# A change to a kernel

A Trainium2 kernel in raw Bass. Each change is traced through the code before it is run; then its result is given, and at the end why.

## The inputs

From the reference program:

~~~python
D_MODEL = 1024
BATCH = 1
SEQ = 512
DEPTH = 1
DEC_BATCH = 1
DEC_SEQ = 256
PAST_LEN = 128
MIX_W = D_MODEL
ATT_W = MIX_W // 2
ATT_HEADS = 4
ATT_V_DIM = ATT_W // ATT_HEADS
ATT_QK_DIM = ATT_V_DIM // 2
ROT_DIM = ATT_QK_DIM // 4
ROPE_THETA = 500000.0
Q_BLOCK = 128
M_W = MIX_W - ATT_W
M_HEADS = 4
M_HEAD_DIM = M_W // M_HEADS
M_CHUNK = 128
CONV_K = 5
N_GATES = 4 * M_HEADS
SPLITS = (ATT_W, ATT_W, ATT_W, M_W, M_W, M_W, M_W, N_GATES)
PROJ_W = sum(SPLITS)
SPLIT_AT = tuple(sum(SPLITS[:j + 1]) for j in range(len(SPLITS) - 1))
PEER_HEADS = 8
PEER_QDIM = 256
PEER_HALF = PEER_QDIM // 2
N_KEYS = 128
N_EXPERTS = N_KEYS * N_KEYS
PEER_TOPK = 16
PEER_BLOCK = 128
PLE_DIM = 256
EPS = 1e-6
kernel_name = "hymba_diffattn_mlstm_peer_encoder"
_drawn_inputs = setup_inputs
def setup_inputs(seed: int = 0) -> dict:
    key = jax.random.key(seed)
    ks = jax.random.split(key, 24)
    f32 = jnp.float32
    nrm = lambda k, shape, scale: jax.random.normal(k, shape, f32) * scale
    gain = lambda k, shape: 1.0 + 0.02 * jax.random.normal(k, shape, f32)
    f_bias = jnp.linspace(3.0, 6.0, M_HEADS, dtype=f32)
    zb = jnp.zeros((M_HEADS,), f32)
    gate_off = jnp.stack([zb, f_bias, zb, f_bias])
    gate_bias = (0.1 * jax.random.normal(ks[6], (DEPTH, 4, M_HEADS), f32) + gate_off).reshape(DEPTH, N_GATES)
    return {
        "x_prompt": nrm(ks[0], (BATCH, SEQ, D_MODEL), 1.0),
        "x_sample": nrm(ks[1], (DEC_BATCH, DEC_SEQ, D_MODEL), 1.0),
        "p_prompt": nrm(ks[2], (DEPTH, BATCH, SEQ, PLE_DIM), 1.0),
        "p_sample": nrm(ks[3], (DEPTH, DEC_BATCH, DEC_SEQ, PLE_DIM), 1.0),
        "norm_mix": gain(ks[4], (DEPTH, D_MODEL)),
        "w_in": nrm(ks[5], (DEPTH, D_MODEL, PROJ_W), D_MODEL ** -0.5),
        "gate_bias": gate_bias,
        "conv_qk": nrm(ks[7], (DEPTH, CONV_K, 2 * M_W), CONV_K ** -0.5),
        "lambda_qk": nrm(ks[8], (DEPTH, 4, ATT_QK_DIM), 0.1),
        "attn_gain": gain(ks[9], (DEPTH, ATT_V_DIM)),
        "mlstm_gain": gain(ks[10], (DEPTH, M_W)),
        "w_out": nrm(ks[11], (DEPTH, MIX_W, D_MODEL), MIX_W ** -0.5),
        "norm_ffn": gain(ks[12], (DEPTH, D_MODEL)),
        "peer_wq": nrm(ks[13], (DEPTH, D_MODEL, PEER_HEADS * PEER_QDIM), D_MODEL ** -0.5),
        "peer_subkeys": nrm(ks[14], (DEPTH, PEER_HEADS, 2, N_KEYS, PEER_HALF), PEER_HALF ** -0.5),
        "peer_u": nrm(ks[15], (DEPTH, N_EXPERTS, D_MODEL), D_MODEL ** -0.5),
        "peer_v": nrm(ks[16], (DEPTH, N_EXPERTS, D_MODEL), PEER_HEADS ** -0.5),
        "norm_ple": gain(ks[17], (DEPTH, D_MODEL)),
        "ple_w_gate": nrm(ks[18], (DEPTH, D_MODEL, D_MODEL), D_MODEL ** -0.5),
        "ple_w_proj": nrm(ks[19], (DEPTH, PLE_DIM, D_MODEL), PLE_DIM ** -0.5),
        "norm_final": gain(ks[20], (D_MODEL,)),
    }
def setup_inputs(seed=0):
    import zlib
    import numpy as np
    out = dict(_drawn_inputs(seed))
    spreads = {}
    factors = {'attn_gain': 9.719,
     'mlstm_gain': 8.529,
     'norm_ffn': 9.068,
     'norm_ple': 64.0,
     'norm_final': 8.674}
    for name, (base, spread) in spreads.items():
        noise = np.random.default_rng([zlib.crc32(name.encode()), seed]).standard_normal(out[name].shape)
        drawn = base * np.exp(spread * noise) if base else spread * noise
        out[name] = __import__('jax').numpy.asarray(drawn.astype(out[name].dtype))
    for name, factor in factors.items():
        out[name] = (out[name] * factor).astype(out[name].dtype)
    return out
~~~

## The kernel

This version passes the check below. Parts that the changes do not touch are left out, as marked.

~~~python
from contextlib import ExitStack
import concourse.bass as bass
from concourse import mybir
ALU = mybir.AluOpType
ACT = mybir.ActivationFunctionType
AX = mybir.AxisListType
F32 = mybir.dt.float32
U32 = mybir.dt.uint32
BF16 = mybir.dt.bfloat16
P = 128
D = 1024
DC = D // P
NT = 6
TOK = NT * P
SEQS = [(0, 4), (4, 2)]
H = 4
HALF = 8
QK = 64
NGATE = 16
PH = 8
K16 = 16
NSLOT = PH * K16
EPS = 1e-6
LAM_INIT = 0.2
NEG = -3.0e38
NK = 128
TU = 8
HALF_T = TOK // 2
GRP = 4
NGRP = NK // GRP
U_FIRST = 2
TOPK_STEPS = 48 + 2 + 25 + 10 + 1 + 2
TABLE_STEPS = 5
BLOCKS = [("mq", 1536), ("mk", 2048), ("mv", 2560), ("mo", 3072), ("aq", 0), ("ak", 512), ("av", 1024)]
GATE0 = 3584
NIN = len(BLOCKS)
def hymba_layer(nc, x_a, x_b, pT_a, pT_b, norm_mix, w_in, gate_w, gate_b, conv_w, lambda_qk, attn_gain,
                mlstm_gain, w_out, norm_ffn, peer_wq, subkeysT, uT, peer_v, norm_ple,
                ple_w_gate, ple_w_proj, norm_final, rope, y_a, y_b):
    ctx = ExitStack()
    with ctx:
        def sb(name, shape, dt=F32):
            return ctx.enter_context(nc.sbuf_tensor(name, shape, dt))
        def sem(name):
            return ctx.enter_context(nc.semaphore(name))
        WORDS = 48300
        arena = sb("arena", [P, WORDS])
        def view(at, *dims):
            n = 1
            for d in dims:
                n *= d
            assert at + n <= WORDS, (at, dims)
            v = arena[:, at:at + n]
            if len(dims) == 2:
                return v.rearrange("p (a b) -> p a b", a=dims[0])
            if len(dims) == 3:
                return v.rearrange("p (a b c) -> p a b c", a=dims[0], b=dims[1])
            return v
        X = view(0, NT, D)
        HT_AT = NT * D
        hT = view(HT_AT, DC, TOK)
        catT = hT
        W_AT = HT_AT + DC * TOK
        W = view(W_AT, 2, DC, 512)
        FREE = W_AT + 2 * DC * 512
# ... lines 66 to 102 left out
        G_AT = R1 + 6 * D
        gst = view(G_AT, NK, P)
        X_AT = G_AT + NK * P
# ... lines 106 to 108 left out
        S_AT = X_AT + DC * TOK
        now = view(S_AT, 2 * PH * P)
        cand = view(S_AT + 2048, PH, K16 * K16)
        onehot = view(S_AT + 4096, NSLOT, K16)
        hn2 = view(S_AT, 2, D)
        junk2 = view(S_AT + 2 * D, D)
        wbc2 = view(S_AT + 3 * D, D)
        O_AT = S_AT + 6144
        obf = arena[:, O_AT:O_AT + 4096].bitcast(BF16)
        oh = [obf[:, i * 4096:(i + 1) * 4096].rearrange("p (t a n) -> p t a n", t=TU, a=4) for i in range(2)]
        gst_a = view(O_AT + 4096, 2, TOK)
        subk = view(O_AT, 2 * PH, P)
        qT = view(O_AT + 2048, 2, TOK)
        sst = view(O_AT + 3584, 2, NT, P)
        assert O_AT + 4096 + 2 * TOK <= WORDS
        vf = view(G_AT, 2, GRP, D)
# ... lines 125 to 136 left out
        spos = [0]
        def tiny(*dims, dt=F32):
            n = 1
            for d in dims:
# ... lines 141 to 179 left out
        kp = [0]
        def peer_tiny(*dims, dt=F32):
            n = 1
            for d in dims:
                n *= d
            v = pk[:, kp[0]:kp[0] + n]
            kp[0] += n
            assert kp[0] <= 2800
            if dt != F32:
                v = v.bitcast(dt)
            if len(dims) == 2:
                v = v.rearrange("p (a b) -> p a b", a=dims[0])
            elif len(dims) == 3:
                v = v.rearrange("p (a b c) -> p a b c", a=dims[0], b=dims[1])
            return v
        def pk_bf16(*dims):
            n = 1
            for d in dims:
                n *= d
            v = peer_tiny(n // 2).bitcast(BF16)
            return v.rearrange("p (a b) -> p a b", a=dims[0]) if len(dims) == 2 else v
        topv = peer_tiny(PH, 2, K16)
        topi = peer_tiny(PH, 2, K16, dt=U32)
        topf = peer_tiny(PH, 2, K16)
        bestv = peer_tiny(PH, K16)
        bestc = peer_tiny(PH, K16, dt=U32)
        rank_u = peer_tiny(NSLOT, dt=U32)
        rank = peer_tiny(NSLOT)
        e1 = peer_tiny(NSLOT)
        e2 = peer_tiny(NSLOT)
        gate = peer_tiny(NSLOT)
        eT = pk_bf16(5, P)
        rest = peer_tiny(2, P)
        iota_f = peer_tiny(NK)
        iota_b = pk_bf16(NK)
        gsum = peer_tiny(PH)
        iota16 = peer_tiny(K16)
        ps = ctx.enter_context(nc.psum_tensor("ps", [P, 8, 512], F32))
        x_ready = [sem(f"x_ready{t}") for t in range(NT)]
        w_ready = [sem(f"w_ready{i}") for i in range(2)]
        lam_ready = sem("lam_ready")
# ... lines 221 to 223 left out
        mk = sem("mk")
        N = {k: {e: sem(f"{k}_{e}") for e in ("ssq", "var", "rstd", "hn", "trans", "hT")}
# ... lines 226 to 252 left out
        gelu_done = sem("gelu_done")
        ga_out = [sem("ga_out0"), sem("ga_out1")]
        chosen, tab_trans, tab_done, gate_ready = sem("chosen"), sem("tab_trans"), sem("tab_done"), sem("gate_ready")
        oh_ready = sem("oh_ready")
        g_mm, g_evac = sem("g_mm"), sem("g_evac")
        g_out = sem("g_out")
        x_done, weighed, table_step = sem("x_done"), sem("weighed"), sem("table_step")
        held = {e: sem(f"held_{e}") for e in ("dve", "pool", "act")}
        v_ready = [sem("v_ready0"), sem("v_ready1")]
        ga_ready = [sem("ga_ready0"), sem("ga_ready1")]
        vh_done = sem("vh_done")
        vl_done = sem("vl_done")
        act_done = sem("act_done")
# ... lines 266 to 271 left out
        def seq_of(t):
            return SEQS[0] if t < 4 else SEQS[1]
        def x_rows(t):
            src = x_a if t < 4 else x_b
            r = (t - seq_of(t)[0]) * P
            return src[r:r + P, :]
        def row_of(w):
            return w.rearrange("(a n) -> a n", a=1).to_broadcast([P, D])
        scr_s = nc.dram_tensor("scr_scores", (NT, P, 2 * PH, P), F32, kind="Internal").ap()
        scr_a = nc.dram_tensor("scr_gelu", (NK, P, TOK), F32, kind="Internal").ap()
        scr_g = nc.dram_tensor("scr_gates", (NK, P, TOK), F32, kind="Internal").ap()
        v_rows = peer_v.rearrange("(a b) d -> a b d", b=NK)
        def wait_for(eng, signal, value):
            eng.wait_ge(signal, value)
            if not isinstance(value, int):
                eng.sem_inc(held[{nc.vector.engine: "dve", nc.gpsimd.engine: "pool", nc.scalar.engine: "act"}[eng.engine]], 1)
# ... lines 288 to 292 left out
        PROJ_ENDS = (8, 16, 22, 28, 34, 40, 46)
        def block_read(n):
            if n < NIN:
                return proj_done, PROJ_ENDS[n]
            if n < PQ0:
                return out_done, NT * (n - NIN + 1)
            return pq_done, 4 * (n - PQ0 + 1)
        w_blocks += [ple_w_gate[:, 512 * i:512 * i + 512] for i in range(2)]
        @block.sync
        def _(sp):
            def load_block(n):
                if 2 <= n < PG0:
                    sp.wait_ge(*block_read(n - 2))
                sp.dma_start(W[:, n % 2], w_blocks[n].rearrange("(c p) n -> p c n", p=P)).then_inc(w_ready[n % 2], 16)
# ... lines 307 to 333 left out
            with sp.Fori(0, NK // 4) as i:
                for k in range(4):
                    sp.wait_ge(u_split, i * 4 + k + 1)
                    sp.dma_start(uf[:, k], uT[bass.ds(i * 4 + k, 1)].rearrange("o p n -> (o p) n")).then_inc(u_ready[k], 16)
            sp.wait_ge(g_out, 16 * NT + 16)
            for b in range(2):
                sp.wait_ge(ga_out[b], 16 * NK // 2 + 16)
            sp.wait_ge(up_done, NK + 2)
            with sp.Fori(0, NGRP // 2) as i:
                for b in range(2):
                    k2 = i * (2 * GRP) + b * GRP
                    sp.wait_ge(vl_done, k2 + GRP)
                    sp.dma_start(vf[:, b], v_rows[:, bass.ds(k2, GRP), :]).then_inc(v_ready[b], 16)
                    sp.wait_ge(act_done, k2 + GRP)
                    sp.dma_start(af[:, b], scr_a[bass.ds(k2, GRP)].rearrange("k p n -> p k n")).then_inc(ga_ready[b], 16)
                    sp.dma_start(gf[:, b], scr_g[bass.ds(k2, GRP)].rearrange("k p n -> p k n")).then_inc(ga_ready[b], 16)
            sp.wait_ge(x_done, 1)
            sp.dma_start(wbc2, row_of(norm_ple)).then_inc(wbc_ready, 16)
            sp.dma_start(pT[:, :, 0:512], pT_a.rearrange("(c p) n -> p c n", p=P)).then_inc(ple_ready, 16)
# ... lines 353 to 366 left out
        def _(pool):
            g = nc.gpsimd
            g.memset(ident[:], 0.0).then_inc(mk, 1)
            g.iota(iota16, pattern=[[1, K16]], base=0, channel_multiplier=0,
                   allow_small_or_imprecise_dtypes=True).then_inc(mk, 1)
            g.iota(iota_f, pattern=[[1, NK]], base=0, channel_multiplier=0,
                   allow_small_or_imprecise_dtypes=True).then_inc(mk, 1)
            pool.wait_ge(mk, 3)
            g.tensor_copy(iota_b, iota_f).then_inc(mk, 1)
            g.affine_select(out=ident[:], in_=ident[:], compare_op=ALU.not_equal, fill=1.0, base=0,
                            pattern=[[-1, P]], channel_multiplier=1).then_inc(made, 1)
            g.memset(preA[:, :, 0:2], 0.0).then_inc(made, 1)
            g.memset(preA[:, :, 514:516], 0.0).then_inc(made, 1)
            g.memset(preB[:, :, 0:2], 0.0).then_inc(made, 1)
            g.memset(preB[:, :, 258:260], 0.0).then_inc(made, 1)
            g.memset(vm[:, :, :, P:P + 1], 1.0).then_inc(made, 1)
            pool.wait_ge(N["mix"]["hn"], NT)
            g.memset(sel, 0.0).then_inc(mk, 1)
            pool.wait_ge(mk, 5)
            for i in range(2 * H):
                row = 32 * (i // H) + i % H
                g.affine_select(out=sel[:, i], in_=sel[:, i], compare_op=ALU.not_equal, fill=-1.0,
                                base=-row, pattern=[[0, P]], channel_multiplier=1).then_inc(made, 1)
            for h in range(H):
                for j in range(NT):
                    for d in range(2):
                        pool.wait_ge(w_exp, 2 * NT * h + 2 * j + d + 1)
                        t0, n = seq_of(j)
                        o = (j - t0) * P
# ... lines 396 to 399 left out
            for q in range(2 * PH):
                pool.wait_ge(ps_copied, q + 1)
                pool.dma_start(scr_s[:, :, q].rearrange("t p n -> p t n"), sst[:, q % 2]).then_inc(score_out[q % 2], 16)
            pool.sem_inc(u_split, 4)
            with pool.Fori(0, NK // 4) as i:
                for k in range(4):
                    n = i * 4 + k
                    wait_for(pool, u_ready[k], i * 16 + 16)
                    wait_for(pool, up_done, n + 1)
                    src = uf[:, k].rearrange("p (c n) -> p c n", c=DC)
                    g.tensor_copy(uh[k % 2], src).then_inc(uh_done, 1)
                    wait_for(pool, uh_done, n + 1)
                    g.tensor_tensor(ul[k % 2], src, uh[k % 2], ALU.subtract).then_inc(u_split, 1)
            pool.sem_inc(vl_done, 2 * GRP)
            with pool.Fori(0, NGRP // 2) as i:
                for b in range(2):
                    for k in range(GRP):
                        n = i * (2 * GRP) + b * GRP + k
                        wait_for(pool, vh_done, n + 1)
                        g.tensor_tensor(vbf[:, b, 1, k], vf[:, b, k], vbf[:, b, 0, k], ALU.subtract).then_inc(vl_done, 1)
        @block.tensor
        def _(pe):
            def norm_transposes(k):
                for t in range(NT):
                    pe.wait_ge(N[k]["hn"], t + 1)
                    for half in range(2):
                        n = 2 * t + half
                        if n >= 2:
                            pe.wait_ge(N[k]["hT"], n - 1)
                        src = (hn if k == "mix" else hn2)[:, t % 2]
                        for c in range(4):
                            mm = nc.tensor.transpose(ps[:, half, c * P:(c + 1) * P],
                                                     src[:, (4 * half + c) * P:(4 * half + c + 1) * P], ident[:])
                        mm.then_inc(N[k]["trans"], 1)
            def contract(out, lhs, rhs, n=DC):
                for c in range(n):
                    mm = nc.tensor.matmul(out, lhs(c), rhs(c), start=(c == 0), stop=(c == n - 1))
                return mm
# ... lines 438 to 447 left out
            def bank_free(g):
                if g < 4:
                    pe.wait_ge(gates_copied, 4)
                else:
                    pe.wait_ge(proj_copied, g - 3)
            def qk_transposes(u):
                pe.wait_ge(rope_done, u + 1)
                if u >= 2:
                    pe.wait_ge(qk_copied, u - 1)
                for c in range(4):
                    mm = nc.tensor.transpose(ps[:, 6 + u % 2, c * P:(c + 1) * P], stg[:, u % 2, c * P:(c + 1) * P], ident[:])
                mm.then_inc(qk_trans, 1)
# ... lines 460 to 524 left out
            def scores_of(m):
                h, t = divmod(m, NT)
                t0, nt = seq_of(t)
                if m >= 2:
                    pe.wait_ge(prob_exp, 2 * (m - 1))
                for c in range(2):
                    mm = nc.tensor.matmul(ps[:, 2 * (m % 2) + c, 0:nt * P], aT[QK * c:QK * c + QK, h, t * P:(t + 1) * P],
                                          aT[QK * c:QK * c + QK, H + h, t0 * P:(t0 + nt) * P], start=True, stop=True)
                mm.then_inc(sc_done, 1)
            def turn(m):
                nt = seq_of(m % NT)[1]
                pe.wait_ge(comb_done, m + 1)
                if m >= 2:
                    pe.wait_ge(combT_done, m - 1)
                for c in range(nt):
                    mm = nc.tensor.transpose(ps[:, 4 + m % 2, c * P:(c + 1) * P], comb[:, m % 2, c * P:(c + 1) * P], ident[:])
                mm.then_inc(ctr_done, 1)
            def values(m):
                h, t = divmod(m, NT)
                t0, nt = seq_of(t)
                pe.wait_ge(combT_done, m + 1)
                if m >= 2:
                    pe.wait_ge(att_done, m - 1)
                contract(ps[:, 6 + m % 2, 0:P], lambda c: combT[:, m % 2, c * P:(c + 1) * P],
                         lambda c: av[:, t0 + c, h * P:(h + 1) * P], nt).then_inc(att_mm, 1)
            pe.wait_ge(num_used, NT * H)
            pe.wait_ge(ws_ready, NT * H)
            MU = NT * H
# ... lines 553 to 592 left out
                def score(q):
                    pe.wait_ge(pq_copied, q + 1)
                    if q >= 1:
                        pe.wait_ge(ps_copied, q)
                    for t in range(NT):
                        mm = nc.tensor.matmul(ps[:, 6 + t // 4, (t % 4) * P:(t % 4 + 1) * P], qT[:, q % 2, t * P:(t + 1) * P],
                                              subk[:, q, :], start=True, stop=True)
                    mm.then_inc(ps_done, 1)
# ... lines 601 to 605 left out
            def up(n, k):
                pe.wait_ge(u_split, n + 5)
                pe.wait_ge(gelu_done, n + 1)
                for c in range(DC):
                    for w, x in ((uh, xh), (uh, xl), (ul, xh)):
                        for b in range(2):
                            mm = nc.tensor.matmul(ps[:, 2 * (k % 2) + b, 0:HALF_T], w[k % 2][:, c, :],
                                                  x[:, c, b * HALF_T:(b + 1) * HALF_T],
                                                  start=(c == 0 and w is uh and x is xh),
                                                  stop=(c == DC - 1 and w is ul))
                mm.then_inc(up_done, 1)
            def gate_matrices(n, k):
                pe.wait_ge(oh_ready, n + 1)
                pe.wait_ge(g_evac, n + 1)
                for i in range(TU):
                    for part in range(3):
                        mm = nc.tensor.matmul(ps[:, 4 + 2 * (k % 2) + i // 4, (i % 4) * P:(i % 4 + 1) * P],
                                              oh[k % 2][:, i, 0, :], oh[k % 2][:, i, 1 + part, :],
                                              start=(part == 0), stop=(part == 2))
                mm.then_inc(g_mm, 1)
            def turn_tables(t):
                pe.wait_ge(gate_ready, t + 1)
                for i, e in enumerate((e1, e2, gate)):
                    mm = nc.tensor.transpose(ps[:, 4, i * P:(i + 1) * P], e, ident[:])
                mm.then_inc(tab_trans, 1)
# ... lines 631 to 634 left out
            with pe.Fori(0, NT) as t:
                pe.wait_ge(g_evac, t * 16 + 2)
                turn_tables(t)
                with pe.Fori(0, P // TU // 4) as i:
# ... lines 639 to 641 left out
            with pe.Fori(U_FIRST + 4 * NT, NK // 4) as i:
                for k in range(4):
                    up(i * 4 + k, k)
            pe.wait_ge(gelu_done, NK + 2)
            pe.wait_ge(g_evac, NT * 16 + 2)
            pe.sem_inc(dn_done, 4 * NT)
            with pe.Fori(0, NGRP // 2) as i:
                for b in range(2):
                    pe.wait_ge(vl_done, i * (2 * GRP) + (b * GRP + 3 * GRP))
                    pe.wait_ge(act_done, i * (2 * GRP) + (b * GRP + 3 * GRP))
                    for o in range(2 * NT):
# ... lines 653 to 660 left out
                        mm.then_inc(dn_done, 1)
            pe.wait_ge(x_done, 1)
            norm_transposes("ple")
            pe.wait_ge(N["ple"]["hT"], 2 * NT)
# ... lines 665 to 676 left out
        def _(act):
            a = nc.scalar
            def norm(k):
                for t in range(NT):
                    if k == "mix":
                        act.wait_ge(x_ready[t], 16)
                    j = junk if k == "mix" else junk2
                    if t >= 1:
                        act.wait_ge(N[k]["ssq"], t)
                    a.activation(j, X[:, t], ACT.Square, accum_out=ssq[:, t:t + 1]).then_inc(N[k]["ssq"], 1)
                act.wait_ge(N[k]["var"], 1)
                a.activation(rstd, var, ACT.Sqrt).then_inc(N[k]["rstd"], 1)
            def norm_copies(k):
                for n in range(2 * NT):
                    t, half = divmod(n, 2)
                    act.wait_ge(N[k]["trans"], n + 1)
                    a.activation(hT[:, 4 * half:4 * half + 4, t * P:(t + 1) * P],
                                 ps[:, half, :].rearrange("p (c n) -> p c n", c=4), ACT.Copy).then_inc(N[k]["hT"], 1)
            norm("mix")
            norm_copies("mix")
            def qk_copy(u):
                act.wait_ge(qk_trans, u + 1)
                t, part = u % NT, u // NT
                a.activation(aT[:, H * part:H * part + H, t * P:(t + 1) * P],
                             ps[:, 6 + u % 2, :].rearrange("p (c n) -> p c n", c=4), ACT.Copy).then_inc(qk_copied, 1)
# ... lines 702 to 761 left out
            MU = NT * H
            def exps(m):
                nt = seq_of(m % NT)[1]
                act.wait_ge(nm_done, m + 1)
                if m >= 2:
                    act.wait_ge(comb_done, m - 1)
                else:
                    act.wait_ge(num_done, MU)
                for c in range(2):
                    a.activation(prob[:, m % 2, c, 0:nt * P], ps[:, 2 * (m % 2) + c, 0:nt * P], ACT.Exp,
                                 bias=nmax[:, m % 2, c:c + 1], scale=QK ** -0.5,
                                 accum_out=z[:, m % 2, c:c + 1]).then_inc(prob_exp, 1)
            def copy_turned(m):
                nt = seq_of(m % NT)[1]
                act.wait_ge(ctr_done, m + 1)
                if m >= 2:
                    act.wait_ge(att_mm, m - 1)
                a.activation(combT[:, m % 2, 0:nt * P], ps[:, 4 + m % 2, 0:nt * P], ACT.Copy).then_inc(combT_done, 1)
            def take_att(m):
                h, t = divmod(m, NT)
                act.wait_ge(att_mm, m + 1)
                a.activation(att[:, t, h * P:(h + 1) * P], ps[:, 6 + m % 2, 0:P], ACT.Copy)
                if m >= 1:
                    act.wait_ge(att_done, m)
                a.activation(junk_sq, ps[:, 6 + m % 2, 0:P], ACT.Square,
                             accum_out=ass_[:, t * H + h:t * H + h + 1]).then_inc(att_done, 1)
# ... lines 788 to 797 left out
            for t in range(NT):
# ... lines 799 to 802 left out
                for h in range(H):
                    ins = a.activation(catT[:, H + h, t * P:(t + 1) * P], ps[:, 1, h * P:(h + 1) * P], ACT.Copy,
                                       scale=mgain[:, h:h + 1])
                ins.then_inc(cat_done, 1)
            act.wait_ge(out_added, 2 * NT)
            norm("ffn")
            norm_copies("ffn")
            for q in range(2 * PH):
# ... lines 811 to 813 left out
                a.activation(qT[:, q % 2, 0:512], ps[:, 2 + 2 * (q % 2), :], ACT.Copy)
                a.activation(qT[:, q % 2, 512:TOK], ps[:, 3 + 2 * (q % 2), 0:256], ACT.Copy).then_inc(pq_copied, 1)
            act.sem_inc(gelu_done, 2)
            for b in range(2):
                act.sem_inc(ga_out[b], 16)
            act.sem_inc(g_out, 16)
            def gelu(n, k, pairs):
                wait_for(act, ga_out[k % 2], pairs * 16 + 16)
                wait_for(act, up_done, n + 3)
                a.activation(gst_a[:, k % 2].rearrange("p (b n) -> p b n", b=2),
                             ps[:, 2 * (k % 2):2 * (k % 2) + 2, 0:HALF_T], ACT.Gelu).then_inc(gelu_done, 1)
                wait_for(act, gelu_done, n + 3)
                act.dma_start(scr_a[bass.ds(n, 1)].rearrange("o p n -> (o p) n"), gst_a[:, k % 2]).then_inc(ga_out[k % 2], 16)
            def gate_exps(t):
                wait_for(act, best_ready, t + 1)
                a.activation(gate, bestv.rearrange("p a b -> p (a b)"), ACT.Exp).then_inc(gate_e, 1)
            def load_scores(t):
                wait_for(act, chosen, t)
                act.dma_start(now, scr_s[bass.ds(t, 1)].rearrange("o p q n -> (o p) (q n)")).then_inc(now_ready, 16)
            for q in range(2):
                act.wait_ge(score_out[q], 16 * PH)
# ... lines 835 to 838 left out
                for k in range(4):
                    gelu(i * 4 + k, k, i * 2 + k // 2)
            QT = P // TU // 4
            def tile_gelus(t, more):
                if more:
                    load_scores(t + 1)
                for lo, hi in ((0, QT - 1), (QT - 1, QT)):
                    with act.Fori(lo, hi) as i:
                        for k in range(4):
                            gelu(t * 16 + i * 4 + (k + 4 * U_FIRST), k, t * 8 + i * 2 + (k // 2 + 2 * U_FIRST))
                    if more and lo == 0:
                        gate_exps(t + 1)
                wait_for(act, g_evac, t * 16 + 18)
                act.dma_start(scr_g[:, :, bass.ds(t * P, P)].rearrange("k p n -> p k n"), gst).then_inc(g_out, 16)
            with act.Fori(0, NT - 1) as t:
                tile_gelus(t, True)
            tile_gelus(NT - 1, False)
# ... lines 856 to 858 left out
            with act.Fori(0, NGRP // 2) as i:
                for b in range(2):
                    wait_for(act, v_ready[b], i * 16 + 16)
                    wait_for(act, dn_done, i * (4 * NT) + (b + 1) * 2 * NT)
                    for k in range(GRP):
                        a.activation(vbf[:, b, 0, k], vf[:, b, k], ACT.Copy).then_inc(vh_done, 1)
            act.wait_ge(x_done, 1)
            norm("ple")
            norm_copies("ple")
# ... lines 868 to 875 left out
        def _(dve):
            v = nc.vector
            steps = [0]
            def link(ins):
                steps[0] += 1
                ins.then_inc(dve_step, 1)
                dve.wait_ge(dve_step, steps[0])
            def norm(k, gain, loads):
                dve.wait_ge(N[k]["ssq"], NT)
# ... lines 885 to 888 left out
                for t in range(NT):
# ... lines 890 to 894 left out
                    v.scalar_tensor_tensor((hn if k == "mix" else hn2)[:, t % 2], X[:, t], rstd[:, t:t + 1], gain,
                                           ALU.mult, ALU.mult).then_inc(y_ready if k == "fin" else N[k]["hn"], 1)
            norm("mix", wbc, 1)
            dve.wait_ge(consts_ready, 16 * 6)
# ... lines 899 to 904 left out
            dve.wait_ge(gates_copied, 4)
            v.scalar_tensor_tensor(gates["e"], gates["f"], -1.0, gates["f"], ALU.mult, ALU.max).then_inc(gate_abs, 1)
            dve.wait_ge(lam_ready, 16)
            for i in range(2):
                if i:
                    dve.wait_ge(lam_sum, 1)
                v.tensor_tensor_reduce(junk_sq[:, 0:QK], lq[:, 2 * i], lq[:, 2 * i + 1], 1.0, 0.0, ALU.mult, ALU.add,
                                       lsum[:, i:i + 1]).then_inc(lam_sum, 1)
            v.tensor_scalar(again08, again, 1.0 - LAM_INIT, None, ALU.mult).then_inc(lam_done, 1)
            def convolve(c):
                dve.wait_ge(proj_copied, 2 * (c + 1))
                for k in range(5):
                    for src, dst, n in ((preA, mT[:, c, 0:512], 512), (preB, mT[:, c, 512:TOK], 256)):
                        w = convw[:, c, k:k + 1]
                        if k == 0:
                            ins = v.tensor_scalar(dst, src[:, c, 0:n], w, None, ALU.mult)
                        else:
                            ins = v.scalar_tensor_tensor(dst, src[:, c, k:k + n], w, dst, ALU.mult, ALU.add)
                    if k < 4:
                        link(ins)
                ins.then_inc(conv_done, 1)
# ... lines 926 to 930 left out
            def scan(dst, src, op):
                for t0, nt in SEQS:
                    cols = slice(t0 * P, (t0 + nt) * P)
                    v.tensor_tensor_scan(dst[0:32, cols], src[0:32, cols], src[0:32, cols], 0.0, op, ALU.bypass)
                    ins = v.tensor_tensor_scan(dst[32:36, cols][:, ::-1], src[32:36, cols][:, ::-1],
                                               src[32:36, cols][:, ::-1], 0.0, op, ALU.bypass)
                link(ins)
# ... lines 938 to 960 left out
            KSCALE = float(P) ** -0.5
            dve.wait_ge(cols_done, 2)
            for h in range(H):
# ... lines 964 to 974 left out
                for t in range(NT):
# ... lines 976 to 985 left out
                    ins = v.scalar_tensor_tensor(hs, num[:, 1, 0:P], rden[:, 1:2], hs, ALU.mult, ALU.add)
                    ins.then_inc(num_used, 1)
                    dve.wait_ge(num_used, m + 1)
                    o = mo[:, t, h * P:(h + 1) * P]
                    link(v.tensor_tensor(o, o, hs, ALU.mult))
                    v.tensor_tensor_reduce(hs, o, o, 1.0, 0.0, ALU.mult, ALU.add, mss[:, t * H + h:t * H + h + 1]).then_inc(mem_squared, 1)
            MU = NT * H
            def maxima(m):
                nt = seq_of(m % NT)[1]
                dve.wait_ge(sc_done, m + 1)
                b = 2 * (m % 2)
                link(v.tensor_reduce(nmax[:, m % 2], ps[:, b:b + 2, 0:nt * P], AX.X, ALU.max, negate=True))
                v.tensor_scalar(nmax[:, m % 2], nmax[:, m % 2], QK ** -0.5, None, ALU.mult).then_inc(nm_done, 1)
            def combine(m):
                nt = seq_of(m % NT)[1]
# ... lines 1001 to 1008 left out
                if m >= 2:
                    dve.wait_ge(ctr_done, m - 1)
                v.scalar_tensor_tensor(comb[:, s, 0:nt * P], p1, nl, p0, ALU.mult, ALU.add).then_inc(comb_done, 1)
            dve.wait_ge(lam_done, 2)
            for m in range(MU + 1):
# ... lines 1014 to 1024 left out
            for t in range(NT):
                for arr, r in ((att, ars), (mo, mrs)):
                    x = arr[:, t].rearrange("p (h n) -> p h n", h=H)
                    v.tensor_tensor(x, x, r[:, t * H:(t + 1) * H].unsqueeze(2).to_broadcast([P, H, P]),
                                    ALU.mult).then_inc(cnorm, 1)
            for g in range(2 * NT):
                i, t = divmod(g, NT)
# ... lines 1032 to 1037 left out
            for q in range(2 * PH):
# ... lines 1039 to 1042 left out
                v.tensor_copy(sst[:, q % 2, 4:6], ps[:, 7, 0:256].rearrange("p (t n) -> p t n", t=2)).then_inc(ps_copied, 1)
                if q == 1:
                    dve.wait_ge(N["ffn"]["hT"], 2 * NT)
                    v.tensor_copy(xh, hT).then_inc(x_split, 1)
                    dve.wait_ge(x_split, 1)
                    v.tensor_tensor(xl, hT, xh, ALU.subtract).then_inc(x_split, 1)
            dve.wait_ge(mk, 4)
            def choose(t):
                k = [0]
                def tlink(ins):
                    k[0] += 1
                    ins.then_inc(topk_step, 1)
                    wait_for(dve, topk_step, t * TOPK_STEPS + k[0])
                def top16(vals, inds, src):
                    tlink(v.max(vals[:, 0:8], src))
                    v.max_index(inds[:, 0:8], vals[:, 0:8], src)
                    tlink(v.match_replace(src, vals[:, 0:8], src, NEG))
                    tlink(v.max(vals[:, 8:16], src))
                    return v.max_index(inds[:, 8:16], vals[:, 8:16], src)
                wait_for(dve, now_ready, t * 16 + 16)
                for h in range(PH):
                    for half in range(2):
                        last = top16(topv[:, h, half], topi[:, h, half], now[:, (2 * h + half) * P:(2 * h + half + 1) * P])
                        yield
                last.then_inc(chosen, 1)
                wait_for(dve, chosen, t + 1)
                tlink(v.tensor_copy(topf, topi))
                tlink(v.tensor_tensor(cand.rearrange("p h (i j) -> p h i j", i=K16),
                                      topv[:, :, 0].unsqueeze(3).to_broadcast([P, PH, K16, K16]),
                                      topv[:, :, 1].unsqueeze(2).to_broadcast([P, PH, K16, K16]), ALU.add))
                for h in range(PH):
                    last = top16(bestv[:, h], bestc[:, h], cand[:, h])
                    yield
                tlink(last)
                for shift, half, e in ((True, 0, e1), (False, 1, e2)):
                    c = bestc.rearrange("p a b -> p (a b)")
                    if shift:
                        tlink(v.tensor_scalar(rank_u, c, 4, None, ALU.logical_shift_right))
                    else:
                        tlink(v.tensor_scalar(rank_u, c, 15, None, ALU.bitwise_and))
                    tlink(v.tensor_copy(rank, rank_u))
                    yield
                    tlink(v.tensor_tensor(onehot, rank.unsqueeze(2).to_broadcast([P, NSLOT, K16]),
                                          iota16.unsqueeze(1).to_broadcast([P, NSLOT, K16]), ALU.is_equal))
                    yield
                    oh4 = onehot.rearrange("p (h j) r -> p h j r", h=PH)
                    tlink(v.tensor_tensor(oh4, oh4, topf[:, :, half].unsqueeze(2).to_broadcast([P, PH, K16, K16]), ALU.mult))
                    yield
                    tlink(v.tensor_reduce(e, onehot, AX.X, ALU.add))
                    yield
                tlink(v.tensor_copy(gsum, bestv[:, :, 0]))
                v.tensor_tensor(bestv, bestv, gsum.unsqueeze(2).to_broadcast([P, PH, K16]), ALU.subtract).then_inc(best_ready, 1)
                yield "exp"
                wait_for(dve, gate_e, t + 1)
                g3 = gate.rearrange("p (h n) -> p h n", h=PH)
                tlink(v.tensor_reduce(gsum, g3, AX.X, ALU.add))
                tlink(v.reciprocal(gsum, gsum))
                (v.tensor_tensor(g3, g3, gsum.unsqueeze(2).to_broadcast([P, PH, K16]), ALU.mult)).then_inc(gate_ready, 1)
                assert k[0] == TOPK_STEPS, k[0]
            def tables(t):
                k = [0]
                def tlink(ins):
                    k[0] += 1
                    ins.then_inc(table_step, 1)
                    wait_for(dve, table_step, t * TABLE_STEPS + k[0])
                wait_for(dve, tab_trans, t + 1)
                v.tensor_copy(eT[:, 0:2].rearrange("p a n -> p (a n)"), ps[:, 4, 0:2 * P])
                g = ps[:, 4, 2 * P:3 * P]
                tlink(v.tensor_copy(eT[:, 2], g))
                tlink(v.tensor_tensor(rest[:, 0], g, eT[:, 2], ALU.subtract))
                tlink(v.tensor_copy(eT[:, 3], rest[:, 0]))
                tlink(v.tensor_tensor(rest[:, 1], rest[:, 0], eT[:, 3], ALU.subtract))
                tlink(v.tensor_copy(eT[:, 4], rest[:, 1]))
                assert k[0] == TABLE_STEPS
            def build(n, j):
                wait_for(dve, g_mm, n + 1)
                for i in range(TU):
                    col = TU * j + i
                    v.tensor_scalar(oh[j % 2][:, i, 0, :], iota_b, eT[:, 0, col:col + 1], None, ALU.is_equal)
                    for part in range(3):
                        ins = v.tensor_scalar(oh[j % 2][:, i, 1 + part, :], iota_b, eT[:, 1, col:col + 1],
                                              eT[:, 2 + part, col:col + 1], ALU.is_equal, ALU.mult)
                ins.then_inc(oh_ready, 1)
            def evacuate(n, j):
                wait_for(dve, g_mm, n + 3)
                for b in range(2):
                    col = TU * j + 4 * b
                    ins = v.tensor_copy(gst[:, :, col:col + 4].rearrange("p k t -> p t k"),
                                        ps[:, 4 + 2 * (j % 2) + b, :].rearrange("p (t k) -> p t k", t=4))
                ins.then_inc(g_evac, 1)
            def tile_gates(t, following):
                tables(t)
                steps = following
                for j in range(P // TU + 1):
                    if j < P // TU:
                        build(t * 16 + j, j)
                    if j == 1:
                        wait_for(dve, g_out, t * 16 + 16)
                    if j >= 1:
                        evacuate(t * 16 + j - 1, j - 1)
                    if steps is not None and 1 <= j:
                        for _ in range(4 if j < 12 else 100):
                            if next(steps, "end") in ("exp", "end") and j < 13:
                                break
            v.sem_inc(g_evac, 2)
            for _ in choose(0):
                pass
            with dve.Fori(0, NT - 1) as t:
                tile_gates(t, choose(t + 1))
            tile_gates(NT - 1, None)
            v.sem_inc(act_done, 2 * GRP)
            v.sem_inc(add_done, 16)
            wait_for(dve, gelu_done, NK + 2)
            def weigh(n, b, k, i):
                if k == 0:
                    wait_for(dve, ga_ready[b], i * 32 + 32)
                    wait_for(dve, dn_done, i * (4 * NT) + (b + 1) * 2 * NT)
                x = af[:, b, k]
                v.tensor_tensor(x, x, gf[:, b, k], ALU.mult).then_inc(weighed, 1)
                dve.wait_ge(weighed, n * 2 + 1)
                v.tensor_copy(abf[:, b, 0, k], x).then_inc(weighed, 1)
                dve.wait_ge(weighed, n * 2 + 2)
                v.tensor_tensor(abf[:, b, 1, k], x, abf[:, b, 0, k], ALU.subtract).then_inc(act_done, 1)
            def add_banks(n0, b, outs):
                for o in outs:
                    t, half = divmod(o, 2)
                    dve.wait_ge(dn_done, n0 + (o + 1 + 4 * NT))
                    dve.wait_ge(add_done, n0 + (o + 5))
                    x = X[:, t, half * 512:half * 512 + 512]
                    v.tensor_tensor(x, ps[:, (b * 2 * NT + o) % 8, :], x, ALU.add).then_inc(add_done, 1)
            def group(i, b, more):
                for k in range(GRP):
                    if more:
                        if b == 0:
                            weigh(i * (2 * GRP) + (GRP + k), 1, k, i)
                        else:
                            weigh(i * (2 * GRP) + (2 * GRP + k), 0, k, i + 1)
                    add_banks(i * (4 * NT) + b * 2 * NT, b, range(3 * k, 3 * k + 3))
# ... lines 1181 to 1187 left out
            dve.wait_ge(add_done, NGRP * 2 * NT + 16)
            v.memset(junk2[:, 0:1], 0.0).then_inc(x_done, 1)
            norm("ple", wbc2, 3)
            for g in range(2 * NT):
# ... lines 1192 to 1200 left out
def kernel(**inputs):
# ... lines 1202 to 1204 left out
    def arr(name):
        return np.ascontiguousarray(inputs[name])
# ... lines 1207 to 1235 left out
    args = [nc.dram_tensor(k, a.shape, mybir.dt.from_np(a.dtype), kind="ExternalInput").ap() for k, a in arrays.items()]
    args += [nc.dram_tensor(k, (n, D), F32, kind="ExternalOutput").ap() for k, n in (("y_a", 4 * P), ("y_b", 2 * P))]
# ... lines 1238 to 1241 left out
~~~

## The check

Each version is built for the chip and then run in the instruction-level simulator with its race detector on. The run must end, and the outputs must be finite and agree with the reference within bounds. A version can fail by a data race, a semaphore race, a deadlock, NaN or inf, wrong values, a read of memory that it has not written, or a refusal by the build. The simulator fills memory that was never written with NaN and refuses most reads of bytes that still belong to an earlier tile. The race detector takes semaphore waits and drains, with what follows from them, as order. Queue order serves between TensorE's matmuls and transposes, except in the row-tile case below; on another engine it does not order a compute instruction's write after an earlier compute instruction's read, whatever the distance. It also counts as data races, when nothing orders them, two engines on one PSUM bank and 32-partition quadrant, reads included; two matmuls from different row tiles of one tiling mode into one bank and quadrant; and two Pool instructions in which different Q7 cores both read or both write the same 16 partitions, the cores being counted from each operand's start partition. A wait on an engine's compute instruction covers its earlier compute instructions. Most reads of SBUF or PSUM bytes last written under another tensor's name are refused, padding included.

## Change 1, to the kernel above

~~~diff
--- before.py
+++ after.py
@@ -30,7 +30,6 @@
 NGRP = NK // GRP
 U_FIRST = 2
 TOPK_STEPS = 48 + 2 + 25 + 10 + 1 + 2
-TABLE_STEPS = 5
 BLOCKS = [("mq", 1536), ("mk", 2048), ("mv", 2560), ("mo", 3072), ("aq", 0), ("ak", 512), ("av", 1024)]
 GATE0 = 3584
 NIN = len(BLOCKS)
@@ -114,8 +113,7 @@
         junk2 = view(S_AT + 2 * D, D)
         wbc2 = view(S_AT + 3 * D, D)
         O_AT = S_AT + 6144
-        obf = arena[:, O_AT:O_AT + 4096].bitcast(BF16)
-        oh = [obf[:, i * 4096:(i + 1) * 4096].rearrange("p (t a n) -> p t a n", t=TU, a=4) for i in range(2)]
+        oh = view(O_AT, 2 * TU, 2, NK)
         gst_a = view(O_AT + 4096, 2, TOK)
         subk = view(O_AT, 2 * PH, P)
         qT = view(O_AT + 2048, 2, TOK)
@@ -192,12 +190,6 @@
             elif len(dims) == 3:
                 v = v.rearrange("p (a b c) -> p a b c", a=dims[0], b=dims[1])
             return v
-        def pk_bf16(*dims):
-            n = 1
-            for d in dims:
-                n *= d
-            v = peer_tiny(n // 2).bitcast(BF16)
-            return v.rearrange("p (a b) -> p a b", a=dims[0]) if len(dims) == 2 else v
         topv = peer_tiny(PH, 2, K16)
         topi = peer_tiny(PH, 2, K16, dt=U32)
         topf = peer_tiny(PH, 2, K16)
@@ -208,10 +200,8 @@
         e1 = peer_tiny(NSLOT)
         e2 = peer_tiny(NSLOT)
         gate = peer_tiny(NSLOT)
-        eT = pk_bf16(5, P)
-        rest = peer_tiny(2, P)
+        eT = peer_tiny(3, P)
         iota_f = peer_tiny(NK)
-        iota_b = pk_bf16(NK)
         gsum = peer_tiny(PH)
         iota16 = peer_tiny(K16)
         ps = ctx.enter_context(nc.psum_tensor("ps", [P, 8, 512], F32))
@@ -256,7 +246,7 @@
         oh_ready = sem("oh_ready")
         g_mm, g_evac = sem("g_mm"), sem("g_evac")
         g_out = sem("g_out")
-        x_done, weighed, table_step = sem("x_done"), sem("weighed"), sem("table_step")
+        x_done, weighed = sem("x_done"), sem("weighed")
         held = {e: sem(f"held_{e}") for e in ("dve", "pool", "act")}
         v_ready = [sem("v_ready0"), sem("v_ready1")]
         ga_ready = [sem("ga_ready0"), sem("ga_ready1")]
@@ -372,7 +362,6 @@
             g.iota(iota_f, pattern=[[1, NK]], base=0, channel_multiplier=0,
                    allow_small_or_imprecise_dtypes=True).then_inc(mk, 1)
             pool.wait_ge(mk, 3)
-            g.tensor_copy(iota_b, iota_f).then_inc(mk, 1)
             g.affine_select(out=ident[:], in_=ident[:], compare_op=ALU.not_equal, fill=1.0, base=0,
                             pattern=[[-1, P]], channel_multiplier=1).then_inc(made, 1)
             g.memset(preA[:, :, 0:2], 0.0).then_inc(made, 1)
@@ -382,7 +371,7 @@
             g.memset(vm[:, :, :, P:P + 1], 1.0).then_inc(made, 1)
             pool.wait_ge(N["mix"]["hn"], NT)
             g.memset(sel, 0.0).then_inc(mk, 1)
-            pool.wait_ge(mk, 5)
+            pool.wait_ge(mk, 4)
             for i in range(2 * H):
                 row = 32 * (i // H) + i % H
                 g.affine_select(out=sel[:, i], in_=sel[:, i], compare_op=ALU.not_equal, fill=-1.0,
@@ -618,10 +607,9 @@
                 pe.wait_ge(oh_ready, n + 1)
                 pe.wait_ge(g_evac, n + 1)
                 for i in range(TU):
-                    for part in range(3):
-                        mm = nc.tensor.matmul(ps[:, 4 + 2 * (k % 2) + i // 4, (i % 4) * P:(i % 4 + 1) * P],
-                                              oh[k % 2][:, i, 0, :], oh[k % 2][:, i, 1 + part, :],
-                                              start=(part == 0), stop=(part == 2))
+                    s = TU * (k % 2) + i
+                    mm = nc.tensor.matmul(ps[:, 4 + 2 * (k % 2) + i // 4, (i % 4) * P:(i % 4 + 1) * P],
+                                          oh[:, s, 0], oh[:, s, 1], start=True, stop=True)
                 mm.then_inc(g_mm, 1)
             def turn_tables(t):
                 pe.wait_ge(gate_ready, t + 1)
@@ -817,6 +805,13 @@
             for b in range(2):
                 act.sem_inc(ga_out[b], 16)
             act.sem_inc(g_out, 16)
+            act.sem_inc(g_evac, 2)
+            def evacuate(n, k, i):
+                wait_for(act, g_mm, n + 3)
+                for b in range(2):
+                    ins = a.activation(gst[:, :, bass.ds(i * (4 * TU) + (TU * k + 4 * b), 4)].rearrange("p k t -> p t k"),
+                                       ps[:, 4 + 2 * (k % 2) + b, :].rearrange("p (t k) -> p t k", t=4), ACT.Copy)
+                ins.then_inc(g_evac, 1)
             def gelu(n, k, pairs):
                 wait_for(act, ga_out[k % 2], pairs * 16 + 16)
                 wait_for(act, up_done, n + 3)
@@ -842,10 +837,12 @@
             def tile_gelus(t, more):
                 if more:
                     load_scores(t + 1)
+                wait_for(act, g_out, t * 16 + 16)
                 for lo, hi in ((0, QT - 1), (QT - 1, QT)):
                     with act.Fori(lo, hi) as i:
                         for k in range(4):
                             gelu(t * 16 + i * 4 + (k + 4 * U_FIRST), k, t * 8 + i * 2 + (k // 2 + 2 * U_FIRST))
+                            evacuate(t * 16 + i * 4 + k, k, i)
                     if more and lo == 0:
                         gate_exps(t + 1)
                 wait_for(act, g_evac, t * 16 + 18)
@@ -1046,7 +1043,7 @@
                     v.tensor_copy(xh, hT).then_inc(x_split, 1)
                     dve.wait_ge(x_split, 1)
                     v.tensor_tensor(xl, hT, xh, ALU.subtract).then_inc(x_split, 1)
-            dve.wait_ge(mk, 4)
+            dve.wait_ge(mk, 3)
             def choose(t):
                 k = [0]
                 def tlink(ins):
@@ -1100,51 +1097,26 @@
                 (v.tensor_tensor(g3, g3, gsum.unsqueeze(2).to_broadcast([P, PH, K16]), ALU.mult)).then_inc(gate_ready, 1)
                 assert k[0] == TOPK_STEPS, k[0]
             def tables(t):
-                k = [0]
-                def tlink(ins):
-                    k[0] += 1
-                    ins.then_inc(table_step, 1)
-                    wait_for(dve, table_step, t * TABLE_STEPS + k[0])
                 wait_for(dve, tab_trans, t + 1)
-                v.tensor_copy(eT[:, 0:2].rearrange("p a n -> p (a n)"), ps[:, 4, 0:2 * P])
-                g = ps[:, 4, 2 * P:3 * P]
-                tlink(v.tensor_copy(eT[:, 2], g))
-                tlink(v.tensor_tensor(rest[:, 0], g, eT[:, 2], ALU.subtract))
-                tlink(v.tensor_copy(eT[:, 3], rest[:, 0]))
-                tlink(v.tensor_tensor(rest[:, 1], rest[:, 0], eT[:, 3], ALU.subtract))
-                tlink(v.tensor_copy(eT[:, 4], rest[:, 1]))
-                assert k[0] == TABLE_STEPS
+                v.tensor_copy(eT.rearrange("p a n -> p (a n)"), ps[:, 4, 0:3 * P]).then_inc(tab_done, 1)
+                wait_for(dve, tab_done, t + 1)
             def build(n, j):
                 wait_for(dve, g_mm, n + 1)
                 for i in range(TU):
-                    col = TU * j + i
-                    v.tensor_scalar(oh[j % 2][:, i, 0, :], iota_b, eT[:, 0, col:col + 1], None, ALU.is_equal)
-                    for part in range(3):
-                        ins = v.tensor_scalar(oh[j % 2][:, i, 1 + part, :], iota_b, eT[:, 1, col:col + 1],
-                                              eT[:, 2 + part, col:col + 1], ALU.is_equal, ALU.mult)
+                    col, s = TU * j + i, TU * (j % 2) + i
+                    v.tensor_scalar(oh[:, s, 0], iota_f, eT[:, 0, col:col + 1], None, ALU.is_equal)
+                    ins = v.tensor_scalar(oh[:, s, 1], iota_f, eT[:, 1, col:col + 1], eT[:, 2, col:col + 1],
+                                          ALU.is_equal, ALU.mult)
                 ins.then_inc(oh_ready, 1)
-            def evacuate(n, j):
-                wait_for(dve, g_mm, n + 3)
-                for b in range(2):
-                    col = TU * j + 4 * b
-                    ins = v.tensor_copy(gst[:, :, col:col + 4].rearrange("p k t -> p t k"),
-                                        ps[:, 4 + 2 * (j % 2) + b, :].rearrange("p (t k) -> p t k", t=4))
-                ins.then_inc(g_evac, 1)
             def tile_gates(t, following):
                 tables(t)
                 steps = following
-                for j in range(P // TU + 1):
-                    if j < P // TU:
-                        build(t * 16 + j, j)
-                    if j == 1:
-                        wait_for(dve, g_out, t * 16 + 16)
-                    if j >= 1:
-                        evacuate(t * 16 + j - 1, j - 1)
+                for j in range(P // TU):
+                    build(t * 16 + j, j)
                     if steps is not None and 1 <= j:
                         for _ in range(4 if j < 12 else 100):
                             if next(steps, "end") in ("exp", "end") and j < 13:
                                 break
-            v.sem_inc(g_evac, 2)
             for _ in choose(0):
                 pass
             with dve.Fori(0, NT - 1) as t:
~~~

### Trace

1. Hunks in order.
- `TABLE_STEPS` is removed.
- `oh` becomes fp32 `view(O_AT, 2 * TU, 2, NK)`.
- `pk_bf16`, `rest` and `iota_b` go, and `eT` becomes fp32 `[3, P]`.
- `table_step` goes.
- Pool loses the `iota_b` copy, and `wait_ge(mk, 5)` becomes 4.
- PE `gate_matrices` issues one fp32 matmul per token into banks 4 to 7.
- ACT gains `sem_inc(g_evac, 2)`, `evacuate` (reads banks 4 to 7, writes `gst`) and a `g_out` wait.
- The DVE wait on `mk` goes from 4 to 3.
- `tables` is one copy that signals `tab_done`; `build` is fp32; the DVE `evacuate`, its `g_out` wait and its `g_evac` seed go.

2. Space. `oh` takes 16·2·128 = 4096 words, the same as `obf`, and ends at `gst_a` (`O_AT + 4096`). In `pk`, 320+256+64 = 640 words are freed and 384 added. `oh` still aliases `subk`, `qT` and `sst` inside the one tensor `arena`. `build` follows `choose(0)`, which waits on `now_ready`, and that load follows `act.wait_ge(score_out[q], 16 * PH)`, so the earlier users are finished.

3. `mk`. The increments are now: memset `ident` 1, `iota16` 2, `iota_f` 3, memset `sel` 4. Pool waits for 3 before going on, so 3 means exactly the first three. `pool.wait_ge(mk, 4)` covers `sel`. `dve.wait_ge(mk, 3)` covers both iotas that DVE reads. The `affine_select` on `ident` stays behind `pool.wait_ge(mk, 3)`.

4. `tab_done` is declared in the passing code on the line with `chosen`, and no printed line uses it there. The new wait for t+1 meets one increment per tile. Does bank 4 get a gate matmul while `tables` reads it? `gate_matrices(16t)` waits `oh_ready >= 16t+1`, which comes from `build`, behind the `tab_done` wait. Does `tables(t+1)` overwrite `eT` under `build` of tile t? It waits on `tab_trans`, which follows `pe.wait_ge(g_evac, t * 16 + 2)` for the new tile, then `g_mm`, then `oh_ready` of the last `build`. That chain orders it.

5. `g_evac` is seeded with 2 and counts one per evacuation, now all on ACT. `gate_matrices(n)` waits n+1, that is evacuate(n-2), which used the same banks `4 + 2*(k%2)`. `evacuate` waits `g_mm >= n+3`, the value the DVE version used, which fits a seed of 2 on `g_mm` in left-out lines. For n=0 it needs matrix 0; for n=95 it needs 98. The final total is 2+96 = 98 = `NT * 16 + 2`. `turn_tables(t)` writes bank 4 after all ACT reads of tile t-1. The seed is incremented on ACT before any gelu, so PE is not starved.

6. Columns. QT = 128/8/4 = 4. The offset is `32i + 8k + 4b`, which equals the old `TU*j + 4b` with j = 4i+k. It runs from 0 to 96+24+4 = 124, so the last slice is 124:128. The bank parity k%2 equals j%2. The source is fp32 PSUM and the destination SBUF, both legal for ScalarE. The destination offset is now register-held on a compute operand; the Trainium skill ("SBUF — State Buffer") says such a start is not checked for alignment, and 4-byte elements stay aligned. Whether the builder accepts `bass.ds` here is not shown.

7. `gst` reuse. `wait_for(act, g_out, t * 16 + 16)` needs the seed plus t stores, so the store of tile t-1 has finished reading `gst`. The store itself waits `g_evac >= 16t+18`, all 16 evacuations. Only one store is in flight on `g_out`.

8. Matmul. Each matmul has `start=True, stop=True` on its own 128 columns, so nothing accumulates and the clearing of bank bits is harmless. The result is Σ over slots of onehot(e1)·onehot(e2)·gate in fp32, which replaces the three bf16 parts. `build(n)` waits `g_mm >= n+1`, matrix n-2, the reader of slots `TU*(j%2)+i`. Both pointer scalars are fp32.

9. Is there a cycle now that ACT evacuates in line with gelu? The ACT order in tile t is gelu(16t+8+j), evacuate(16t+j). Lines 639 to 641, the order of `up` and `gate_matrices` on PE, are left out. With m = 16t+j, up(m+8) needs gelu(m+6), and gate(m) needs evacuate(m-2). Both belong to ACT step m-2, so either order within a PE step is satisfied. At a tile boundary PE waits for evacuate(16t-1), whose preceding gelu needs up(16t+7) from the previous tile's last step.

10. Is there a cycle through `gate_exps`? ACT runs it after evacuate(16t+11) and waits on `best_ready`. `choose` yields 16+8+8 = 32 times before "exp". With 4 per j from j=1, j=1..8 consume 32, and j=9 emits the `best_ready` instruction, yields "exp" and breaks. At j=10, after build(16t+10), the generator resumes with `wait_for(dve, gate_e, t + 1)`.

11. Follow that wait. DVE blocks after build(10) until `gate_exps(t+1)`. On ACT, `gate_exps` comes after the loop `(0, QT - 1)`, i = 0..2, whose last body is evacuate(16t+11) with `g_mm >= 16t+14`, matrix 11. `gate_matrices(11)` waits `oh_ready >= 16t+12`, which is build(11), and build(11) stands behind the blocked DVE wait.

12. Recount of the yields, since the finding rests on it. The first loop gives PH·2 = 16, the second PH = 8, and the two halves four each, 8. `next` call 33 returns "exp". The guard `1 <= j` starts calls at j=1, so call 33 falls at j=9, and the break ends that j only. Call 34 at j=10 runs to the end of the generator, including the `gate_e` wait. With a `g_mm` seed of s, the wait for 14 needs 14-s matrices. The passing `build(0)` wait for 1 and old `evacuate` placement give s = 2, so 12 matrices are needed while 11 are built.

13. Why the passing code had no such cycle. There `gate_exps` needed only gelus up to 16t+19, that is PE `up` steps up to index 11. Whether those avoid matrix 11 depends on lines 639 to 641, and the passing run shows that they do. The new evacuate(11) adds a direct dependence on build(11), whatever that order is.

14. Weighing. Space, `mk`, bank ordering and values close. The riskiest operand is the dynamic `gst` slice, which could at most be refused at build. The cycle is DVE (`gate_e`) → ACT (`g_mm >= 14`) → PE (`oh_ready >= 12`) → DVE build(11). It is met in tile t=0 on every schedule, so the forecast is a deadlock.

Verdict before the run: it deadlocks (chance of passing: 4 in 100).

### Result

The version deadlocked.

~~~text
DeadlockException: Deadlock detected!
simulate(): machine quiescent with 5 timeline(s) still parked — deadlock:
  Core 0: DVE waits for ACT, ACT waits for PE, PE waits for DVE.
  The program has branches, so an instruction said to be still to come may never run.
  Core 0: DVE is stuck at I-7188 (EventSemaphore, just before kernel.py:1095): gate_e (Sem186) is 1 and must be >= 2. ACT I-4533 (Activation, kernel.py:824) would add 1, but comes 10 instructions after I-4512, where ACT is stuck.
  Core 0: ACT is stuck at I-4512 (EventSemaphore, just before kernel.py:812): g_mm (Sem207) is 13 and must be >= 14. PE I-2585 (Matmult, kernel.py:611) adds 1 on each pass of its loop, and PE is stuck in that loop at I-2775; 3 more instructions would add to it.
  Core 0: PE is stuck at I-2775 (EventSemaphore, just before kernel.py:611): oh_ready (Sem206) is 11 and must be >= 12. DVE I-6496 (TensorScalarPtr, kernel.py:1108) adds 1 on each pass of its loop, and DVE is stuck in that loop at I-7188; 31 more instructions would add to it.
  Core 0: SP is stuck at I-8105 (FusedRegOps, just before kernel.py:327): u_split (Sem197) is 26 and must be >= 27. PL I-401 (TensorTensor, kernel.py:401) adds 1 on each pass of its loop, and PL is stuck in that loop at I-417; 3 more instructions would add to it.
  Core 0: PL is stuck at I-417 (EventSemaphore, just before kernel.py:399): up_done (Sem198) is 22 and must be >= 23. PE I-2573 (Matmult, kernel.py:601) adds 1 on each pass of its loop, and PE is stuck in that loop at I-2775; 7 more instructions would add to it.
~~~

## Trying a fix

Steps 10 to 14 found this: `gate_e` 1 of 2 stops DVE before build(11), `g_mm` 13 of 14 stops ACT in evacuate(11), and `oh_ready` 11 of 12 stops PE. A repair must run `gate_exps(t + 1)` before evacuate(11); splitting ACT's loop after evacuate(7) supplies that.

~~~diff
--- before.py
+++ after.py
@@ -839,5 +839,5 @@
                     load_scores(t + 1)
                 wait_for(act, g_out, t * 16 + 16)
-                for lo, hi in ((0, QT - 1), (QT - 1, QT)):
+                for lo, hi in ((0, QT - 2), (QT - 2, QT)):
                     with act.Fori(lo, hi) as i:
                         for k in range(4):
~~~

After evacuate(7), ACT waits for `best_ready`, issued after build(9). That build needs matrix 7, which needs only evacuate(5), so ACT can serve `gate_exps` before DVE blocks at j=10. Column offsets and totals stay the same, since i still covers 0 to 3. The new position is safe only if PE's left-out order puts no later gelu before matrix 7; the likely up(m+8) needs gelu(m+6). A race or value fault in later tiles could have been hidden, but the counts close. Chance of passing: 88 in 100.

The patched version passed the check.

The run confirms that the split loop breaks the circle of waits with ACT's evacuation kept; the patched version was not run on a chip. It cures the fault. ACT now waits on `best_ready` before gelu 16 to 19 and evacuate 8 to 11. "must run" is false: stepping `choose` in `tile_gates` so that build(11) precedes the `gate_e` wait would, by the same counts, also serve. "needs only evacuate(5)" omits build(7), by `oh_ready`. up(m+8) was a guess at left-out lines.

## Why change 1 failed

The rule comes from the code: each stream issues in order, so a wait holds back every signal its stream gives later. Before the change the evacuation ran on DVE, and no `g_mm` wait stood before `gate_exps` on ACT. Nothing in the circle is peculiar to the checker: the code's waits cannot be met on a chip either, so it would hang (not run).

The trace in hindsight. Steps 10 and 11 decided it, and they hold. Steps 5 and 12 inferred an initial 2 on `g_mm` from left-out lines; the message agrees, 13 after 11 matrices. Steps 9 and 13 rested on the left-out PE order; `up_done` at 22, the value gelu 19 waits for, confirms step 13's reading that those gelus did not need matrix 11. Step 4 rested on `tab_done` having no unprinted user, and step 6 left `bass.ds` on the `gst` slice open. The program built and ran eleven such evacuations, which settles the slice, and the patched version passed with the same `tab_done` lines, which bears out step 4. Neither version was run on a chip.

To carry over. When a step moves to another engine's stream, its waits now hold back everything queued behind it there. List the signals that stream gives later, find who waits for them, and count by hand whether that waiter has already issued the work the moved step needs, especially where a generator is stepped inside a loop.
